# A change to a kernel

A Trainium2 kernel in raw Bass. Each change is traced through the code before it is run; then its result is given, and at the end why.

## The inputs

From the reference program:

~~~python
D_MODEL = 1024
BATCH = 1
SEQ = 256
DEPTH = 2
GRID_W = 64
CTX_LEN = 256
EPS = 1e-6
N_MOD = 9
DN_HEADS = 4
DN_HEAD_DIM = 128
DN_WIDTH = DN_HEADS * DN_HEAD_DIM
CONV_WIDTH = 3
DN_CHUNK = 64
DIFF_HEADS = 4
DIFF_QK_DIM = 64
DIFF_V_DIM = 2 * DIFF_QK_DIM
DIFF_WIDTH = DIFF_HEADS * DIFF_V_DIM
Q_BLOCK = 128
ROPE_BASE = 10000.0
RET_HEADS = 8
RET_KEY_DIM = D_MODEL // RET_HEADS
RET_VALUE_DIM = 2 * RET_KEY_DIM
RET_V_WIDTH = RET_HEADS * RET_VALUE_DIM
RET_CHUNK = 64
D_FF = 2816
N_AB_LAYERS = (DEPTH + 1) // 2
N_RET_LAYERS = DEPTH // 2
AB_SIZES = [DN_WIDTH] * 4 + [2 * DN_HEADS] * 2 + [DIFF_WIDTH] * 3
AB_IN = sum(AB_SIZES)
RET_SIZES = [RET_HEADS * RET_KEY_DIM] * 2 + [RET_V_WIDTH] * 2
RET_IN = sum(RET_SIZES)
kernel_name = "hybrid_deltanet_diffattn_retention_macaron_dit"
F32 = jnp.float32
~~~

The reference program's inputs, by name, type and shape:

~~~text
x: float32 [1, 256, 1024]
c: float32 [1, 1024]
ctx: float32 [1, 256, 1024]
c_ctx: float32 [1024]
ada_w: float32 [2, 1024, 9216]
ada_b: float32 [2, 9216]
norm_w: float32 [2, 3, 1024]
final_norm_w: float32 [1024]
ffn_w_in: float32 [2, 2, 1024, 5632]
ffn_w_out: float32 [2, 2, 2816, 1024]
ab_w_in: float32 [1, 1024, 3600]
ab_conv_w: float32 [1, 3, 1536]
dn_A_log: float32 [1, 2, 4]
dn_dt_bias: float32 [1, 2, 4]
dn_norm_w: float32 [1, 128]
diff_lambda: float32 [1, 4, 64]
diff_subln_w: float32 [1, 128]
ab_w_out: float32 [1, 1024, 1024]
ret_w_in: float32 [1, 1024, 6144]
ret_decay_logit: float32 [1, 2, 8]
ret_w_out: float32 [1, 2048, 1024]
~~~

## The kernel

This version passes the check below. Parts that the changes do not touch are left out, as marked.

~~~python
import math
import numpy as np
import concourse.bass as bass
from concourse import mybir
F32 = mybir.dt.float32
F32R = mybir.dt.float32r
BF16 = mybir.dt.bfloat16
ALU = mybir.AluOpType
ACT = mybir.ActivationFunctionType
AX = mybir.AxisListType
P = 128
D = 1024
KD = D // P
SEQ = 256
T = 2 * SEQ
NT = T // P
FF = 2816
NF = FF // P
FA, FB = 12, 10
# ... lines 20 to 23 left out
CTX, LAT = slice(0, SEQ), slice(SEQ, T)
NEG = -1.0e30
LEVELS = 7
C_ID, C_ONE, C_TRIF, C_TRIB, C_CUTF, C_CUTB = range(6)
# ... lines 28 to 37 left out
    tok = np.arange(SEQ)
# ... lines 39 to 58 left out
class Tally:
    def __init__(self, sem):
        self.sem, self.n, self.i, self.k = sem, 0, 0, 0
    def inc(self, instruction, by=1):
        instruction.then_inc(self.sem, by)
        self.n += by
    def now(self):
        return self.n + self.i * self.k
    def enter(self, i, k):
        self.i, self.k, self.at = i, k, self.n
    def wait_by(self, eng):
        eng.wait_ge(self.sem, self.now())
    def leave(self, rounds):
        assert self.n - self.at == self.k, (self.n, self.at, self.k)
        self.n = self.at + rounds * self.k
        self.i = self.k = 0
def stages(names):
    return {name: n + 1 for n, name in enumerate(names)}
def build(nc, a):
    sems = {}
    def sem(name):
        if name not in sems:
            sems[name] = nc.alloc_semaphore(name)
        return sems[name]
# ... lines 83 to 85 left out
    def put(name, shape, dt=F32, at=None):
        size = int(np.prod(shape[1:])) * (2 if dt == BF16 else 4)
        if at is None:
            at = cursor[0]
            cursor[0] += (size + 31) // 32 * 32
            assert cursor[0] <= end, (name, cursor[0], end)
        return nc.alloc_sbuf_tensor_at(name, shape, dt, offset=at), at
    x, _ = put("x", [P, KD, T])
    h_parts, at_h = put("h_parts", [P, 2, KD, T], F32R)
    h_lo, h_hi = h_parts[:, 0], h_parts[:, 1]
    first_squares, _ = put("first_squares", [P, KD, T], at=at_h)
    w_raw = [put(f"w_raw{i}", [P, 2048])[0] for i in range(2)]
    w_hi, w_lo = [None, None], [None, None]
    w_hi[0], at_ring = put("w_hi0", [P, 2048], F32R)
    w_lo[0], _ = put("w_lo0", [P, 2048], F32R)
    w_hi[1], _ = put("w_hi1", [P, 2048], F32R)
    w_lo[1], _ = put("w_lo1", [P, 2048], F32R)
    ada_w, at_ada = put("ada_w", [P, 2, D])
    silu_c, _ = put("silu_c", [P, 2, D])
    ada_product, _ = put("ada_product", [P, D], BF16)
    at_r = cursor[0]
    cursor[0] += 72 * 1024
    sil, at_sil = put("sil", [P, 2, T])
    prod, at_prod = put("prod", [P, 2, T])
    const, _ = put("const", [P, NCONST])
    mcol, _ = put("mcol", [P, 2, NADA])
    mbias, _ = put("mbias", [P, NADA])
    norm_g, _ = put("norm_g", [P, 7, KD])
    mod, _ = put("mod", [P, 6, 3, 2, KD])
    mod_tmp, _ = put("mod_tmp", [P, 2, KD])
    conv_w, _ = put("conv_w", [P, 12, 3])
    vecs, _ = put("vecs", [P, 8])
    gate_in, _ = put("gate_in", [P, 2, 32])
    small, _ = put("small", [P, 512])
    hid_parts, _ = put("hid_parts", [P, 2, FA, T], F32R, at=at_r)
    hid_lo, hid_hi = hid_parts[:, 0], hid_parts[:, 1]
    ada00, _ = put("ada00", [P, KD, 2, D], at=at_r)
    w_hi.append(put("w_hi2", [P, 2048], F32R, at=at_r + 56 * 1024)[0])
    w_lo.append(put("w_lo2", [P, 2048], F32R, at=at_r + 48 * 1024)[0])
    idle_tile, _ = put("idle_tile", [P, T], BF16, at=at_r + 64 * 1024)
    one_column, _ = put("one_column", [P, 1], at=at_r + 65 * 1024)
    c_cols = small[:, 440:440 + 2 * KD]
    KB = 1024
    dn, _ = put("dn", [P, 4, DNH, T], at=at_r)
    df, _ = put("df", [P, 2 * DFH, T], at=at_r + 32 * KB)
    df_v, _ = put("df_v", [P, NT, DFH, P], at=at_r + 56 * KB)
    df_o, _ = put("df_o", [P, NT, DFH, P], at=at_r + 64 * KB)
    k_tok, _ = put("k_tok", [P, NT, DNH, P], at=at_r + 32 * KB)
    v_tok, _ = put("v_tok", [P, NT, DNH, P], at=at_r + 40 * KB)
    k_sq, _ = put("k_sq", [P, NT, DNH, P], at=at_r + 48 * KB)
    q_sq, _ = put("q_sq", [P, DNH, T], at=at_r + 16 * KB)
# ... lines 137 to 139 left out
    for c in range(2):
        s0 = spots[10 * c:10 * c + 10]
# ... lines 142 to 155 left out
    levels, _ = put("levels", [P, LEVELS * P], at=at_ring + 28 * KB)
    g_rest, g_exps = (small[:, n:n + 64].rearrange("p (w n) -> p w n", w=2) for n in (160, 224))
    dn_o, _ = put("dn_o", [P, NT, DNH, P], at=at_r + 16 * KB)
    y_dn, _ = put("y_dn", [P, DNH, T], at=at_r)
    o_sq, _ = put("o_sq", [P, NT * DNH, P], at=at_r + 8 * KB)
    df_sq, _ = put("df_sq", [P, NT * DFH, P], at=at_r)
    y_df, _ = put("y_df", [P, DFH, T], at=at_h + 24 * KB)
    rq, _ = put("rq", [P, RH, SEQ], at=at_r)
    rk, _ = put("rk", [P, RH, T], at=at_r + 8 * KB)
    rv, _ = put("rv", [P, NT, 2 * D], at=at_r + 24 * KB)
    rg, _ = put("rg", [P, RH, 2, 256], at=at_r + 56 * KB)
    ry_span, _ = put("ry_span", [P, 4, 16, SEQ], F32R, at=at_r + 8 * KB)
    ry_parts = ry_span[:, 0:4:3]
    ry_lo, ry_hi = ry_span[:, 0], ry_span[:, 3]
    rc, _ = put("rc", [P, 8 * SEQ], at=at_ada)
    r_decay = [put(f"r_decay{i}", [P, 6 * P], at=(at_ada + 8 * KB, at_h)[i])[0] for i in range(2)]
# ... lines 172 to 177 stand in the diff
        return const[:, i * P:(i + 1) * P]
    ident, ones = c_(C_ID), c_(C_ONE)
    def over(ap, n):
        return ap.unsqueeze(1).to_broadcast([P, n, ap.shape[1]])
    def spread(ap, n):
        return ap.unsqueeze(2).to_broadcast([P, ap.shape[1], n])
    runs = []
# ... lines 185 to 199 stand in the diff
    run("diff", 6, 2048, tiles("w_ab", 0))
    run("ab", 1, D, lambda r: a["w_ab16"])
    run("conv", 6, 2048, tiles("w_ab", 6))
# ... lines 203 to 205 left out
    ffn_runs(2)
    run("retg", 8, 2048, tiles("w_ret_t", 0))
    run("retq", 4, 2048, tiles("w_ret", 0))
# ... lines 209 to 215 stand in the diff
    def walk(eng, name, body, tallies=(), skip=0, unrolled=False):
        _, s0, n, _, _ = R[name]
        looped = 0 if unrolled else (n - 2 - skip) // 2
        for r in range(skip):
            body(s0 + r, (s0 + r) % 2, r, ELEMS[s0 + r + 2])
        if looped >= 2:
            with eng.Fori(0, looped) as i:
                for t, k in tallies:
                    t.enter(i, k)
                for b in range(2):
                    r = skip + 2 * i + b
                    body(s0 + r, (s0 + skip + b) % 2, r, ELEMS[s0 + skip + b])
                for t, k in tallies:
                    t.leave(looped)
            first = skip + 2 * looped
        else:
            first = skip
        for r in range(first, n):
            s = s0 + r
            body(s, s % 2, r, ELEMS[s + 2] if s + 2 < STEPS else 0)
    raw_ready = [sem(f"raw_ready{i}") for i in range(2)]
    hi_ready = sem("hi_ready")
    lo_ready = sem("lo_ready")
    step_done = sem("step_done")
    acc_free = sem("acc_free")
# ... lines 241 to 243 left out
    hidden_lo = sem("hidden_lo")
# ... lines 245 to 247 left out
    root_done = sem("root_done")
    inverse_done = sem("inverse_done")
    rstd_done = sem("rstd_done")
# ... lines 251 to 256 left out
    ada_dot = sem("ada_dot")
    loaded = sem("loaded")
    c_silu = sem("c_silu")
# ... lines 260 to 266 stand in the diff
    for n in norms[1:]:
        squares_before[n] = count
        count += TAIL if n in SEAMS else KD
    seam_made, seam_placed, seam_squared = sem("seam_made"), sem("seam_placed"), sem("seam_squared")
    seam_summed, seam_rooted, seam_inverse, seam_spread = (sem(f"seam_{n}") for n in ("summed", "rooted", "inverse", "spread"))
# ... lines 272 to 278 left out
    ups_before = {}
    count = 0
    for j in range(4):
        for part, nf in (("a", FA), ("b", FB)):
# ... lines 283 to 285 left out
    ADA_START = 2 * KD
# ... lines 287 to 289 left out
    ada00_ready = [sem(f"ada00_ready{k}") for k in range(KD)]
    idle_set, even_squared, odd_squared = sem("idle_set"), sem("even_squared"), sem("odd_squared")
    pair_summed = sem("pair_summed")
# ... lines 293 to 298 stand in the diff
        def scale_and_shift(k):
            sp.dma_start(first_weights(k), a["ada00"][k]).then_inc(ada00_ready[k], 16)
        sp.dma_start(c_cols, a["c_cols"]).then_inc(c_cols_loaded, 16)
        for i in range(KD // 2):
            sp.dma_start(x[:, 2 * i:2 * i + 2], a["xT"][:, 2 * i:2 * i + 2]).then_inc(x_loaded[i], 16)
        weights(0)
        scale_and_shift(0)
        sp.dma_start(silu_c[:, 0, :], a["c_ctx"].partition_broadcast(P)).then_inc(c_loaded, 16)
        sp.dma_start(silu_c[:, 1, :], a["c"][0, :].partition_broadcast(P)).then_inc(c_loaded, 16)
# ... lines 308 to 311 left out
        for name, s0, n, elems, source in runs:
            def load(s, slot, r):
                sp.wait_ge(lo_ready, s - 1)
                src = source(r)
                sp.dma_start(w_raw[slot][:, 0:elems], src).then_inc(raw_ready[slot], 16)
            first = 2 if s0 == 0 else 0
            m = (n - first) // 2
            if m >= 2:
                with sp.Fori(0, m) as i:
                    for b in range(2):
                        load(s0 + first + 2 * i + b, (s0 + first + b) % 2, first + 2 * i + b)
# ... lines 323 to 333 stand in the diff
            if wait:
                pool.wait_ge(ada_dot, 2 * t - 2)
            index = t - ADA_START
# ... lines 337 to 339 left out
        for dst, key in ((conv_w[:], "conv_w"), (vecs[:, 0:1], "dn_norm"), (vecs[:, 1:2], "subln")):
            pool.dma_start(dst, a[key]).then_inc(loaded, 16)
        pool.dma_start(const[:, 2 * P:], a["const"][:, 2 * P:]).then_inc(loaded, 16)
        pool.dma_start(gate_in[:, 0, :], a["a_log"][0, :].partition_broadcast(P)).then_inc(loaded, 16)
        pool.dma_start(gate_in[:, 1, :], a["dt_bias"][0, :].partition_broadcast(P)).then_inc(loaded, 16)
        pool.dma_start(small[:, 0:16], a["ret_decay"][0, :].partition_broadcast(P)).then_inc(loaded, 16)
        pool.dma_start(small[:, 64:320], a["lam"][0, :].partition_broadcast(P)).then_inc(loaded, 16)
# ... lines 347 to 356 left out
        pool_retention(pool)
    S_U3, S_RO = R["up3a"][1], R["retout"][1]
    for n, at in enumerate((24, 40)):
# ... lines 360 to 367 stand in the diff
        if freed is not None:
            act.wait_ge(step_done, freed)
        elif not (isinstance(s, int) and s < 3):
            act.wait_ge(step_done, s - 1)
        act.activation(w_hi[parts_of(s, slot)][:, 0:elems], w_raw[slot][:, 0:elems], ACT.Copy).then_inc(hi_ready, 1)
    def act_up(act, name, cols):
        n = cols.stop - cols.start
        u0 = ups_before[name] - ups_before["up3a"]
        def body(s, slot, r, ahead):
            act.wait_ge(step_done, s + 1)
            if cols == LAT:
                act.activation(sil[:, slot, :].rearrange("p (u t) -> p u t", u=2), ps[:, 2 * slot:2 * slot + 2, CTX],
                               ACT.Copy).then_inc(lat_copied, 1)
            else:
# ... lines 382 to 399 stand in the diff
        return 0 if norm == "n00" else KD // 2 + whole.index(norm) - 1
    def act_square(act, norm, r, slot, cols):
        n = cols.stop - cols.start
# ... lines 403 to 405 left out
        act.activation(out, x[:, bass.ds(r, 1), cols].rearrange("p a n -> p (a n)"),
                       ACT.Square).then_inc(sq_ready, 1)
    warm_root, _ = put("warm_root", [P, 1])
    warmed = sem("warmed")
    SEAM = (NRM, NRM + 1)
    def act_down_norm(act, name, norm, cols):
        s0 = R[name][1]
        def body(s, slot, r, ahead):
            if norm in SEAMS and isinstance(r, int) and r >= TAIL:
                if r == TAIL:
                    act_seam(act, norm, s0 + TAIL)
                return
            if isinstance(r, int) and r == KD - 1:
                act.activation(warm_root[:], vecs[:, 2:3], ACT.Sqrt).then_inc(warmed, 1)
            if ahead and norm == "n12" and isinstance(r, int) and r >= KD - 2:
                split_hi(act, s + 2, slot, ahead, freed=S_RO)
            elif ahead:
                split_hi(act, s + 2, slot, ahead)
            act.wait_ge(acc_free, s + 3)
            act_square(act, norm, r, slot, cols)
        walk(act, name, body, skip=2)
    def scaled_part(c, cols):
        return (prod[:, 0, cols], prod[:, 1, cols], sil[:, 1, cols], sil[:, 0, cols])[c % 4]
    def act_seam(act, norm, s6):
# ... lines 430 to 437 left out
        def root(half):
            t = token_tiles(SEAMS[norm][half])
            act.wait_ge(seam_summed, done + half + 1)
            act.activation(norm_columns(norm, 0, 0)[:, t.start:t.stop], ps[:, SEAM[half], t.start:t.stop], ACT.Sqrt,
                           bias=vecs[:, 2:3], scale=1.0 / D).then_inc(seam_rooted, 1)
# ... lines 443 to 464 left out
        cols = SEAMS[norm][half]
# ... lines 466 to 468 left out
    def act_root(act, norm, t0, scale):
        k = norms.index(norm)
        act.wait_ge(ssq_done, sums_before(norm) + (KD // 2 if norm == "n00" else 1))
        act.activation(norm_columns(norm, t0, 0), ps[:, NRM, t0:NT], ACT.Sqrt, bias=vecs[:, 2:3],
                       scale=scale).then_inc(root_done, 1)
    def act_modulate(act, norm):
        k, base_c = norms.index(norm), chunks_before[norm]
        def one(c, b):
            act.wait_ge(normed, base_c + c + 1)
            if norm == "n00":
# ... lines 479 to 483 left out
                act.activation(mod[:, 0, 1, :, c], mcol[:, :, c] if c else ps[:, 5, 2:4], ACT.Identity,
                               bias=mbias[:, c:c + 1]).then_inc(first_mod, 1)
# ... lines 486 to 488 left out
            for st, cols in live(norm):
                last = act.activation(sil[:, b, cols], prod[:, b, cols], ACT.Identity,
                                      bias=mod[:, k, 1, st, bass.ds(c, 1)], scale=mod[:, k, 0, st, bass.ds(c, 1)])
# ... lines 492 to 506 left out
        for c in range(KD):
            act.wait_ge(normed, base_c + c + 1)
            act.activation(h_hi[:, c, LAT], scaled_part(c, LAT), ACT.Identity,
                           bias=mod[:, k, 1, 1, c:c + 1]).then_inc(h_hi_done, 1)
# ... lines 511 to 515 left out
        return ((1, LAT),) if norm in ("n12", "fin") else ((0, CTX), (1, LAT))
    ALL = slice(0, T)
    def scalar_program(act):
        act.dma_start(const[:, 0:2 * P], a["const"][:, 0:2 * P]).then_inc(const_loaded, 16)
        act.dma_start(mbias[:], a["mbias"]).then_inc(mod_loaded, 16)
        act.dma_start(norm_g[:], a["norm_g"]).then_inc(mod_loaded, 16)
        act.wait_ge(sem("eps_set"), 1)
        act.activation(warm_root[:], vecs[:, 2:3], ACT.Sqrt).then_inc(warmed, 1)
        for r in range(0, KD, 2):
            act.wait_ge(x_loaded[r // 2], 16)
            act.activation(first_squares[:, r], x[:, r], ACT.Square).then_inc(even_squared, 1)
# ... lines 527 to 544 left out
        act_up(act, "up2a", ALL)
        act_plain(act, "down2a")
        act_up(act, "up2b", ALL)
        act_down_norm(act, "down2b", "n11", ALL)
# ... lines 549 to 560 stand in the diff
        dve.tensor_tensor(w_lo[parts_of(s, slot)][:, 0:elems], w_raw[slot][:, 0:elems],
                          w_hi[parts_of(s, slot)][:, 0:elems].bitcast(F32), ALU.subtract).then_inc(lo_ready, 1)
    def ada_tile(dve, t, slot):
        dve.wait_ge(ada_ready[slot], 8 * (t - ADA_START - slot) + 16)
# ... lines 565 to 570 left out
    def dve_up(dve, name, cols, ada):
        u0, t0 = ups_before[name], ada_next[0]
        n = cols.stop - cols.start
        def body(s, slot, r, ahead):
            if cols == LAT:
                dve.wait_ge(lat_copied, u0 - ups_before["up3a"] + r + 1)
                parts = sil[:, slot, :].rearrange("p (u t) -> p u t", u=2)
                dve.tensor_tensor(parts, ps[:, 2 * slot:2 * slot + 2, LAT], parts, ALU.add).then_inc(acc_free, 1)
# ... lines 579 to 581 left out
                dve.wait_ge(hidden_lo, u0 + r - 1)
                dve.tensor_tensor(prod[:, slot, 0:n], sil[:, slot, 0:n], sil[:, slot, n:2 * n], ALU.mult) \
                   .then_inc(lat_product, 1)
            else:
                dve.wait_ge(silu_done, u0 + r + 1)
                if not (isinstance(r, int) and u0 + r < 2):
                    dve.wait_ge(hidden_lo, u0 + r - 1)
                dve.tensor_tensor(prod[:, slot, 0:n], sil[:, slot, 0:n], ps[:, 2 * slot + 1, cols], ALU.mult) \
                   .then_inc(acc_free, 1)
# ... lines 591 to 593 left out
            dve.tensor_tensor(hid_lo[:, bass.ds(r, 1), cols].rearrange("p a n -> p (a n)"), prod[:, slot, 0:n],
                              hid_hi[:, bass.ds(r, 1), cols].rearrange("p a n -> p (a n)").bitcast(F32),
                              ALU.subtract).then_inc(hidden_lo, 1)
            for q in range(ada):
                ada_tile(dve, t0 + ada * r + q, (t0 + q) % 2)
        walk(dve, name, body, skip=2)
        ada_next[0] += ada * R[name][2]
    def dve_down(dve, name, norm_gate, streams, ada, norm=None):
        k, t0 = norms.index(norm_gate), ada_next[0]
        total = streams[-1][1].stop - streams[0][1].start
        def body(s, slot, r, ahead):
            if norm and not (isinstance(r, int) and (r < 2 or norm in SEAMS and r > TAIL)):
                dve.wait_ge(sq_ready, squares_before[norm] + r)
                dve.wait_ge(sq_added, adds_before(norm) + r - 2)
                dve.tensor_tensor(sil[:, 0, 0:total], sil[:, 0, 0:total], prod[:, 1 - slot, 0:total], ALU.add) \
                   .then_inc(sq_added, 1)
            if not (norm in SEAMS and isinstance(r, int) and r >= TAIL):
                dve.wait_ge(step_done, s + 1)
            if norm in SEAMS and isinstance(r, int) and r >= TAIL:
                if r == TAIL:
                    dve_seam(dve, norm, k, s)
                return
            parts = streams if streams is BOTH else ((1, CTX), (1, LAT))
            for n, (st, cols) in enumerate(parts):
                xc = x[:, bass.ds(r, 1), cols if streams is BOTH else LAT].rearrange("p a n -> p (a n)")
                if n and streams is not BOTH:
                    order_v.inc(last)
                    order_v.wait_by(dve)
                last = dve.scalar_tensor_tensor(out=xc, in0=ps[:, 2 * slot, cols],
                                                scalar=mod[:, k, 2, st, bass.ds(r, 1)], in1=xc,
                                                op0=ALU.mult, op1=ALU.add)
            last.then_inc(acc_free, 1)
            if ahead:
                split_lo(dve, s + 2, slot, ahead)
            if ada:
                ada_tile(dve, t0 + r, (t0 + slot + R[name][1]) % 2)
        walk(dve, name, body, skip=2 if norm else 0, tallies=() if streams is BOTH else ((order_v, 2),))
        ada_next[0] += R[name][2] if ada else 0
# ... lines 632 to 644 left out
        def inverse(half):
            t = token_tiles(SEAMS[norm][half])
            dve.wait_ge(seam_rooted, done + half + 1)
            dve.reciprocal(norm_columns(norm, 0, 8)[:, t.start:t.stop], norm_columns(norm, 0, 0)[:, t.start:t.stop]) \
               .then_inc(seam_inverse, 1)
        def scale(half, c):
            dve_seam_scale(dve, norm, half, c, s6)
# ... lines 652 to 685 left out
        cols = SEAMS[norm][half]
# ... lines 687 to 698 left out
        cols = SEAMS[norm][half]
# ... lines 700 to 712 left out
        order_v.inc(dve.scalar_tensor_tensor(out=mod[:, k, 0], in0=mod_tmp[:], scalar=1.0,
                                             in1=over(norm_g[:, k, :], 2), op0=ALU.add, op1=ALU.mult))
        dve.tensor_tensor(mod[:, k, 1], mcol[:, :, t:t + KD], bias(0), ALU.add).then_inc(mod_ready, 1)
        order_v.wait_by(dve)
    def dve_gate(dve, norm):
        k = norms.index(norm)
        t = 3 * KD * k + 2 * KD
        dve.wait_ge(ada_dot, 2 * (t + KD))
        order_v.inc(dve.tensor_tensor(mod_tmp[:], mcol[:, :, t:t + KD], over(mbias[:, t:t + KD], 2), ALU.add))
        order_v.wait_by(dve)
        order_v.inc(dve.tensor_scalar(mod[:, k, 2], mod_tmp[:], 1.0 if k % 3 == 1 else 0.5, None, ALU.mult))
        order_v.wait_by(dve)
    def norm_columns(norm, t0, at):
        first = 320 + 16 * norms.index(norm) + at
        return small[:, first + t0:first + NT]
    def dve_inverse(dve, norm, t0):
        dve.wait_ge(root_done, whole.index(norm) + 1)
        dve.reciprocal(norm_columns(norm, t0, 8), norm_columns(norm, t0, 0)).then_inc(inverse_done, 1)
    def dve_modulate(dve, norm):
        base_c, cols = chunks_before[norm], streams_of(norm)
# ... lines 733 to 753 left out
    ONLY = ((1, LAT),)
    def vector_program(dve):
        dve.memset(vecs[:, 2:3], EPS).then_inc(sem("eps_set"), 1)
        dve.memset(vecs[:, 3:4], 0.0).then_inc(sq_added, 1)
        for slot in range(2):
# ... lines 759 to 806 left out
        dve.memset(vecs[:, 6:7], 0.0).then_inc(ada_dot, 2 * ADA_START)
# ... lines 808 to 829 left out
        dve_up(dve, "up2b", ALL, 0)
        dve_mod(dve, "n11")
        dve_down(dve, "down2b", "n10", BOTH, 0, norm="n11")
# ... lines 833 to 853 stand in the diff
            lo = w_lo[slot][:, off + k * P:off + (k + 1) * P]
            pe.matmul(out, lo, rhs_hi(k), start=first and k == 0, stop=False)
            pe.matmul(out, hi, rhs_lo(k), start=False, stop=False)
            mm = pe.matmul(out, hi, rhs_hi(k), start=False, stop=last and k == nk - 1)
        return mm
    def pe_ready(pe, s):
        pe.wait_ge(lo_ready, s + 1)
        pe.wait_ge(acc_free, s + 1)
    def joint_products(pe, out, slot, off, parts, start, stop):
        pe.matmul(out, w_hi[slot][:, off:off + P], parts, start=start, stop=stop, skip_group_check=True)
        return pe.matmul(out[:, LAT], w_lo[slot][:, off:off + P], parts[:, 1], start=False, stop=stop,
# ... lines 865 to 871 stand in the diff
                if cols == LAT:
                    mm = joint_products(pe, ps[:, 2 * slot + u, :], slot, u * D + k * P, h_parts[:, :, k, LAT],
                                        k == 0, k == KD - 1)
# ... lines 875 to 884 left out
        mm.then_inc(step_done, 1)
    def pe_last_pairs(pe):
        for n in range(KD + 1):
            for i, k in ((0, n + 1), (1, n)) if n else ((0, 0), (0, 1), (1, 0)):
# ... lines 889 to 892 left out
                pe.wait_ge(h_lo_done, chunks_before["n12"] + k + 1)
# ... lines 894 to 896 left out
                if k == KD - 1:
                    mm.then_inc(step_done, 1)
    def pe_pairs(pe, name, cols, norm=None):
        def body(s, slot, r, ahead):
            if norm in SEAMS and isinstance(r, int) and r < 2:
                if r == 0:
                    pe_seam_pairs(pe, name, norm, s - 2)
                return
# ... lines 905 to 917 stand in the diff
                           start=r == 0 and t == t0, stop=r == KD - 1, skip_group_check=True)
        return mm
    def pe_seam_sum(pe, norm, half, s6, part):
        cols, bank = SEAMS[norm][half], SEAM[half]
        if part == 0:
            pe.wait_ge(sq_added, adds_before(norm) + TAIL - 1)
        pe.wait_ge(seam_squared, 4 * seam_before[norm] + 2 * half + part + 1)
# ... lines 925 to 931 left out
    def pe_seam_spread(pe, norm, half):
        cols, inverse = SEAMS[norm][half], norm_columns(norm, 0, 8)
# ... lines 934 to 938 left out
    def pe_seam_pairs(pe, name, norm, s6):
        s0 = R[name][1]
        for half, cols in enumerate(SEAMS[norm]):
# ... lines 942 to 956 left out
        for _ in range(n):
            pe.matmul(ps[:, 7, :], idle_tile[:, 0:P], idle_tile[:], start=True, stop=True)
    def pe_first_pairs(pe):
        def narrow(n, w):
            for k in range(KD):
                mm = pe.matmul(ps[:, 5 + n % 2, 2 * w:2 * w + 2], first_weights(n)[:, w, k * P:(k + 1) * P],
                               c_cols[:, 2 * k:2 * k + 2], start=k == 0 and w == 0, stop=k == KD - 1,
                               skip_group_check=True)
            return mm
        def scale(n):
            pe.wait_ge(ada00_ready[n], 16)
            if n >= 2:
                pe.wait_ge(first_mod, n - 1)
            narrow(n, 0).then_inc(scale_made, 1)
# ... lines 971 to 1004 left out
    def pe_down(pe, name, nk, parts, cols, norm=None, up=None, t0=0, ready=None, joined=0, begun=None):
        s0 = R[name][1]
        def half_chunk(i, half, between=lambda k: None):
            slot, cols = (s0 + TAIL + i) % 2, SEAMS[norm][half]
            for k in range(nk):
                lo, hi = (parts(k)[:, n, cols] for n in range(2))
# ... lines 1011 to 1017 left out
        def tail(pe):
# ... lines 1019 to 1023 left out
            def first(k):
# ... lines 1025 to 1029 left out
        def first_two(s):
            for k, i in [(k, i) for k in range(joined) for i in range(2)] + \
# ... lines 1032 to 1039 left out
                if k == nk - 1:
                    mm.then_inc(step_done, 1)
        def body(s, slot, r, ahead):
# ... lines 1043 to 1055 left out
            if up and isinstance(r, int) and r == 0:
                pe.wait_ge(hidden_lo, up - 1)
            for k in range(nk):
                if up and isinstance(r, int) and r == 0 and k == nk - 1:
                    pe.wait_ge(hidden_lo, up)
# ... lines 1061 to 1067 left out
                lo, hi = parts(k)[:, 0], parts(k)[:, 1]
                pe.matmul(ps[:, 2 * slot, cols], wlo, hi, start=k == 0, stop=False)
                pe.matmul(ps[:, 2 * slot, cols], whi, lo, start=False, stop=False)
                mm = pe.matmul(ps[:, 2 * slot, cols], whi, hi, start=False, stop=k == nk - 1)
            mm.then_inc(step_done, 1)
        walk(pe, name, body, skip=2)
# ... lines 1074 to 1079 stand in the diff
        pe.wait_ge(inverse_done, whole.index(norm) + 1)
        inverse = norm_columns(norm, 0, 8)
        for t in range(t0, NT):
# ... lines 1083 to 1088 stand in the diff
            pe_pairs(pe, name, cols, norm=of if part == "a" else None)
            pe_down(pe, f"down{j}{part}", nf, lambda k: hid_parts[:, :, k, cols], cols,
                    norm=norm if part == "b" else None, up=ups_before[name] + nf, t0=t0)
    def tensor_program(pe):
# ... lines 1093 to 1115 left out
        pe_ffn(pe, 1, ALL, "n02", "n10", 0)
        pe_ffn(pe, 2, ALL, "n10", "n11", 0)
        pe_ret(pe)
# ... lines 1119 to 1126 stand in the diff
    ab_turned, ab_placed = sem("ab_turned"), sem("ab_placed")
    gates, _ = put("gates", [P, 12, 32])
    ab_tok, G_Y, G_ABS, G_EXP, G_S, G_S2, G_POLY, G_OUT = (gates[:, n, :] for n in range(8))
    log_decay, beta, g_tmp = gates[:, 8, :], gates[:, 9, :], gates[:, 10, :]
    ab_raw, _ = put("ab_raw", [P, NT, 16])
# ... lines 1132 to 1135 left out
    attn_s, _ = put("attn_s", [P, 6])
    attn_n, _ = put("attn_n", [P, 4, 8])
# ... lines 1138 to 1161 left out
        order_v.inc(dve.scalar_tensor_tensor(out=p, in0=p, scalar=1.0, in1=s, op0=ALU.add, op1=ALU.mult))
        order_v.inc(dve.tensor_scalar(ab, y, 0.0, None, ALU.max))
        order_v.wait_by(dve)
        order_v.inc(dve.scalar_tensor_tensor(out=out, in0=p, scalar=2.0, in1=ab, op0=ALU.mult, op1=ALU.add))
# ... lines 1166 to 1177 left out
    def pe_diff_values(pe, s, slot, half):
        pe.wait_ge(lo_ready, s + 1)
        for t in range(NT):
            for kc in range(KD // 2):
                k = KD // 2 * half + kc
                hi, lo = (w[slot][:, kc * 512:(kc + 1) * 512] for w in (w_hi, w_lo))
                tokens = slice(t * P, (t + 1) * P)
# ... lines 1185 to 1343 left out
        act.activation(k_root, k_sum, ACT.Sqrt, bias=vecs[:, 2:3]).then_inc(k_rooted, 1)
# ... lines 1345 to 2000 left out
    def dve_ab(dve):
        def body(s, slot, r, ahead):
# ... lines 2003 to 2022 left out
    tables_ready, decays_ready = sem("tables_ready"), sem("decays_ready")
    lg, _ = put("lg", [P, 32])
    rs, _ = put("rs", [P, 2, 6])
    r_exps, r_decayed = sem("ret_exps"), sem("ret_decayed")
    r_scores, r_weighed, r_mixed = sem("ret_scores"), sem("ret_weighed"), sem("ret_mixed")
    r_squared, r_rooted, r_inverse, r_scaled = (sem(f"ret_{n}") for n in ("squared", "rooted", "inverse", "scaled"))
    r_turned, r_hi, r_lo = (sem(f"ret_{n}") for n in ("turned", "hi", "lo"))
# ... lines 2030 to 2033 left out
    def head_slots(eng, body, first=0):
# ... lines 2035 to 2038 left out
    S_RG, S_RV = R["retg"][1], R["retv"][1]
    COS_R, SIN_R = rc[:, 6 * SEQ:7 * SEQ], rc[:, 7 * SEQ:8 * SEQ]
    def windows(decay):
        return bass.AP(tensor=decay.tensor, offset=decay.offset, ap=[decay.ap[0], [P, 2], [1, SEQ]])
# ... lines 2043 to 2048 stand in the diff
        first = 2 * ((S_RV + t // 2) % 2)
        return first + t % 2 if r // 2 % 2 == 0 else 4 + t
    def token_products(pe, out, slot, r, kc, tokens):
        k = KD // 2 * (r % 2) + kc
        hi, lo = (w[slot][:, kc * 512:(kc + 1) * 512] for w in (w_hi, w_lo))
# ... lines 2054 to 2056 left out
    def retout_products(pe, i, first, last):
        slot = (S_RO + i) % 2
# ... lines 2059 to 2063 left out
        if last == 16:
            mm.then_inc(step_done, 1)
    def retout_two(pe):
        for part in ((0, 12, 14), (1, 0, 3), (0, 14, 16), (1, 3, 16)):
            retout_products(pe, *part)
    def pe_ret(pe):
        def gate_body(s, slot, r, ahead):
            pe.wait_ge(lo_ready, s + 1)
            if r == 0:
                pe.wait_ge(acc_free, s + 1)
            elif r % 2 == 0:
                pe.wait_ge(acc_free, s)
# ... lines 2076 to 2109 left out
        def body(h, b, has):
# ... lines 2111 to 2220 left out
    def dve_ret(dve):
# ... lines 2222 to 2268 left out
        def body(h, b, has):
# ... lines 2270 to 2280 left out
            if has(1):
# ... lines 2282 to 2288 left out
                for part in range(2):
                    last = dve.scalar_tensor_tensor(out=r_probs[1 - b][:, 512 * part:512 * (part + 1)]
# ... lines 2291 to 2317 left out
def lay_out(x, c, ctx, c_ctx, ada_w, ada_b, norm_w, final_norm_w, ffn_w_in, ffn_w_out, ab_w_in, ab_conv_w,
# ... lines 2319 to 2328 left out
    tokens = np.concatenate([ctx[0], x[0]], axis=0)
# ... lines 2330 to 2333 left out
    return {
# ... lines 2335 to 2337 left out
        "ada00": np.stack([columns(ada_w[0, :, D:2 * D], KD),
                           np.concatenate([columns(ada_w[0, :, 0:D], KD)[:1],
                                           ada_w[0, :, 0:D].T.reshape(KD, P, D)[1:]])], axis=2),
        "c_cols": np.stack([c_ctx.reshape(KD, P), c.reshape(KD, P)], axis=-1).transpose(1, 0, 2).reshape(P, 2 * KD),
# ... lines 2342 to 2348 stand in the diff
        "w_ret": pairs(ret_w_in[0][:, 0:2 * D], 16),
        "w_ret_t": np.concatenate([in_tokens(ret_w_in[0][:, 4 * D:6 * D]), in_tokens(ret_w_in[0][:, 2 * D:4 * D])]),
        "w_ret_out": columns(ret_w_out[0], KD),
# ... lines 2352 to 2357 left out
def kernel(**inputs):
    from concourse import bacc
    from concourse.bass_utils import run_bass_kernel_spmd
    arrays = {k: np.ascontiguousarray(v) for k, v in lay_out(**{k: np.asarray(v) for k, v in inputs.items()}).items()}
    nc = bacc.Bacc("TRN2", target_bir_lowering=False, num_devices=1)
# ... lines 2363 to 2370 stand in the diff
~~~

## The check

Each version is built for the chip and then run in the instruction-level simulator with its race detector on. The run must end, and the outputs must be finite and agree with the reference within bounds. A version can fail by a data race, a semaphore race, a deadlock, NaN or inf, wrong values, a read of memory that it has not written, or a refusal by the build. The simulator fills memory that was never written with NaN and refuses most reads of bytes that still belong to an earlier tile.

## Change 1, to the kernel above

~~~diff
--- before.py
+++ after.py
@@ -172,6 +172,11 @@
     r_back = [put(f"r_back{i}", [P, 6 * P], at=(at_ada + 11 * KB, at_h + 4 * KB)[i])[0] for i in range(2)]
     r_probs = [put(f"r_probs{i}", [P, 4 * SEQ], at=(at_sil, at_h + 20 * KB)[i])[0] for i in range(2)]
     r_square, _ = put("r_square", [P, 2 * SEQ], at=at_h + 28 * KB)
+    x_rows, _ = put("x_rows", [P, 2, D], at=at_ada)
+    gate_row, _ = put("gate_row", [P, D], at=at_ada + 8 * KB)
+    fin_row, _ = put("fin_row", [P, D], at=at_ada + 14 * KB)
+    y_row, _ = put("y_row", [P, 512], at=at_h)
+    fin_stat = small[:, 64:80]
     ps = nc.alloc_psum_tensor("ps", [P, 8, 512], F32)
     NRM = 4
     def c_(i):
@@ -185,15 +190,15 @@
     def run(name, n, elems, source):
         s0 = sum(r[2] for r in runs)
         runs.append((name, s0, n, elems, source))
-    def ffn_runs(j):
+    def ffn_runs(j, downs=None):
         def up(f0):
             return lambda r: a["w_up"][j, bass.ds(f0 + r, 1)].rearrange("a p n -> (a p) n")
         def down(f0, nf):
             return lambda r: a["w_down"][j, bass.ds(r, 1), :, f0 * P:(f0 + nf) * P].rearrange("a p n -> (a p) n")
-        run(f"up{j}a", FA, 2048, up(0))
-        run(f"down{j}a", KD, FA * P, down(0, FA))
-        run(f"up{j}b", FB, 2048, up(FA))
-        run(f"down{j}b", KD, FB * P, down(FA, FB))
+        downs = downs or [("a", KD, FA * P, down(0, FA)), ("b", KD, FB * P, down(FA, FB))]
+        for (part, n, elems, source), f0, nf in zip(downs, (0, FA), (FA, FB)):
+            run(f"up{j}{part}", nf, 2048, up(f0))
+            run(f"down{j}{part}", n, elems, source)
     def tiles(key, t0):
         return lambda r: a[key][bass.ds(t0 + r, 1)].rearrange("a p n -> (a p) n")
     ffn_runs(0)
@@ -209,7 +214,9 @@
     run("retk", 4, 2048, tiles("w_ret", 4))
     run("retv", 8, 2048, tiles("w_ret_t", 8))
     run("retout", KD, 2048, tiles("w_ret_out", 0))
-    ffn_runs(3)
+    def down_rows(r0):
+        return lambda r: a["w_down_rows"][bass.ds(r0 + r, 1)].rearrange("a p n -> (a p) n")
+    ffn_runs(3, [("a", FA // 2, 2048, down_rows(0)), ("b", FB // 2, 2048, down_rows(FA // 2))])
     R = {r[0]: r for r in runs}
     STEPS = sum(r[2] for r in runs)
     ELEMS = [r[3] for r in runs for _ in range(r[2])]
@@ -260,7 +267,7 @@
     norms = ["n00", "n01", "n02", "n10", "n11", "n12", "fin"]
     TAIL = KD - 2
     SEAMS = {"n01": (CTX, LAT), "n02": (CTX, LAT), "n10": (CTX, LAT), "n11": (LAT, CTX)}
-    whole = [n for n in norms if n not in SEAMS]
+    whole = [n for n in norms if n not in SEAMS and n != "fin"]
     chunks_before = {n: KD * i for i, n in enumerate(whole)}
     seam_before = {n: i for i, n in enumerate(SEAMS)}
     squares_before, count = {"n00": 0}, 0
@@ -293,6 +300,12 @@
     def first_weights(k):
         return ada00[:, KD - 1 - k]
     scale_made, first_dot, first_mod = sem("scale_made"), sem("first_dot"), sem("first_mod")
+    S_D3, S_U3B, S_END = R["down3a"][1], R["up3b"][1], R["down3b"][1] + FB // 2
+    rows_turned, rows_copied, piece_done, piece_added = (sem(n) for n in ("rows_turned", "rows_copied", "piece_done", "piece_added"))
+    means_made, row_weighed, rows_scaled = (sem(n) for n in ("means_made", "row_weighed", "rows_scaled"))
+    PIECES = ((0, 0, 512), (0, 512, 1024), (1, 0, 512), (1, 512, 768), (1, 768, 1024))
+    def evictions(s):
+        return s + 1 - (FA // 2 if isinstance(s, int) and s >= S_U3B else 0)
     def sp_program(sp):
         def weights(k):
             sp.dma_start(w_raw[k][:, 0:ELEMS[k]], runs[0][4](k)).then_inc(raw_ready[k], 16)
@@ -323,11 +336,10 @@
                 first += 2 * m
             for r in range(first, n):
                 load(s0 + r, (s0 + r) % 2, r)
-        for half in range(2):
-            chunks = slice(half * KD // 2, (half + 1) * KD // 2)
-            sp.wait_ge(sem("out_ready"), half + 1)
-            sp.dma_start(a["out"][:, chunks], x[:, chunks, LAT]).then_inc(sem("out_stored"), 16)
-        sp.wait_ge(sem("out_stored"), 32)
+        for tok, cols in ((0, slice(0, D)), (1, slice(D // 2, D))):
+            sp.wait_ge(rows_scaled, tok + 1)
+            sp.dma_start(a["out"][tok, :, cols], x_rows[:, tok, cols]).then_inc(sem("out_stored"), 16)
+        sp.wait_ge(sem("out_stored"), 48)
     ADA_BEFORE_DN = ADA_START + 60 + 2
     def pool_program(pool):
         def tile(t, slot, wait=True):
@@ -360,8 +372,8 @@
         w_hi.append(put(f"w_hi{3 + n}", [P, 2048], F32R, at=at_r + at * KB)[0])
         w_lo.append(put(f"w_lo{3 + n}", [P, 2048], F32R, at=at_r + (at + 8) * KB)[0])
     def parts_of(s, slot):
-        if isinstance(s, int) and s in (2, S_U3, S_U3 + 1):
-            return 2 if s == 2 else 3 + s - S_U3
+        if isinstance(s, int) and s in (2, S_U3, S_U3 + 1, S_END - 1):
+            return 3 + s - S_U3 if s in (S_U3, S_U3 + 1) else 2
         return slot
     def split_hi(act, s, slot, elems, freed=None):
         act.wait_ge(raw_ready[slot], 8 * (s - slot) + 16)
@@ -382,18 +394,55 @@
                 act.activation(sil[:, slot, 0:n], ps[:, 2 * slot, cols], ACT.Silu).then_inc(silu_done, 1)
             if ahead and not (isinstance(s, int) and s in (0, S_U3)):
                 split_hi(act, s + 2, slot, ahead)
-            act.wait_ge(acc_free, s + 3)
+            act.wait_ge(acc_free, evictions(s) + 2)
             if cols == LAT:
                 act.activation(sil[:, slot, 0:n], sil[:, slot, 0:n], ACT.Silu).then_inc(silu_done, 1)
                 act.wait_ge(lat_product, u0 + r + 1)
             act.activation(hid_hi[:, bass.ds(r, 1), cols].rearrange("p a n -> p (a n)"), prod[:, slot, 0:n],
                            ACT.Copy).then_inc(hidden_hi, 1)
+            if name == "up3a" and 2 <= r <= 5:
+                act_copy_rows(act, r - 1)
         walk(act, name, body, unrolled=cols == LAT, skip=2 if name == "up0a" else 0)
+    def act_copy_rows(act, n):
+        if n < 3:
+            bank, first, last = ((7, 0, 512), (6, 512, 768), (4, 768, 1024))[n]
+            act.wait_ge(rows_turned, (3, 3, 6)[n])
+            dst = x_rows[:, 1, 0:512] if n == 0 else x_rows[:, :, first:last]
+            src = ps[:, bank, :] if n == 0 else ps[:, bank, :].rearrange("p (t f) -> p t f", t=2)
+        else:
+            half = n - 3
+            act.wait_ge(rows_turned, 4 + half)
+            dst, src = gate_row[:, 512 * half:512 * (half + 1)], ps[:, 5 + 2 * half, :]
+        act.activation(dst, src, ACT.Copy).then_inc(rows_copied, 1)
     def act_plain(act, name):
         def body(s, slot, r, ahead):
             if ahead:
                 split_hi(act, s + 2, slot, ahead)
         walk(act, name, body)
+    def act_down_rows(act):
+        split_hi(act, S_END - 3, (S_END - 3) % 2, 2048)
+        split_hi(act, S_END - 2, (S_END - 2) % 2, 2048)
+        split_hi(act, S_END - 1, (S_END - 1) % 2, 2048, freed=S_D3)
+        act.activation(warm_root[:], vecs[:, 2:3], ACT.Sqrt).then_inc(warmed, 1)
+        means, order = 0, Tally(means_made)
+        for n, (tok, first, last) in enumerate(PIECES):
+            act.wait_ge(piece_added, n + 1)
+            order.inc(act.activation(sil[:, n % 2, 0:last - first], x_rows[:, tok, first:last], ACT.Square,
+                                     accum_out=fin_stat[:, n:n + 1]))
+            order.wait_by(act)
+            bias = fin_stat[:, 4 + means:5 + means] if first else vecs[:, 2:3]
+            if last == D:
+                act.activation(fin_stat[:, 8 + tok:9 + tok], fin_stat[:, n:n + 1], ACT.Sqrt, bias=bias,
+                               scale=1.0 / D).then_inc(root_done, 1)
+            else:
+                means += 1
+                order.inc(act.activation(fin_stat[:, 4 + means:5 + means], fin_stat[:, n:n + 1], ACT.Identity,
+                                         bias=bias, scale=1.0 / D))
+        act.wait_ge(row_weighed, 1)
+        act.wait_ge(inverse_done, len(whole) + 2)
+        order.inc(act.activation(x_rows[:, 1, 0:512], y_row[:], ACT.Copy, scale=fin_stat[:, 11:12]))
+        order.wait_by(act)
+        act.dma_start(a["out"][1, :, 0:512], x_rows[:, 1, 0:512]).then_inc(sem("out_stored"), 16)
     def adds_before(norm):
         return 1 + sum(TAIL - 1 if n in SEAMS else KD - 2 for n in norms[1:norms.index(norm)])
     def sums_before(norm):
@@ -549,12 +598,12 @@
         act_ret(act)
         act_down_norm(act, "retout", "n12", LAT)
         act_root(act, "n12", 2, 1.0 / D)
+        act_copy_rows(act, 0)
         act_modulate(act, "n12")
         act_up(act, "up3a", LAT)
         act_plain(act, "down3a")
         act_up(act, "up3b", LAT)
-        act_down_norm(act, "down3b", "fin", LAT)
-        act_root(act, "fin", 2, 1.0 / D)
+        act_down_rows(act)
     order_v = Tally(sem("vector_order"))
     def split_lo(dve, s, slot, elems):
         dve.wait_ge(hi_ready, s + 1)
@@ -833,21 +882,49 @@
         dve_ret(dve)
         dve_gate(dve, "n11")
         dve_mod(dve, "n12")
+        dve_gate(dve, "n12")
         dve_down(dve, "retout", "n11", ONLY, 0, norm="n12")
+        dve.wait_ge(rows_turned, 1)
+        dve.tensor_copy(x_rows[:, 0, 0:512], ps[:, 5, :])
         dve_inverse(dve, "n12", 2)
         dve_modulate(dve, "n12")
-        dve_gate(dve, "n12")
         dve_up(dve, "up3a", LAT, 0)
-        dve_down(dve, "down3a", "n12", ONLY, 0)
+        for q in range(FA // 2):
+            split_lo(dve, S_D3 + q + 2, (S_D3 + q) % 2, 2048)
         dve_up(dve, "up3b", LAT, 0)
-        dve_down(dve, "down3b", "n12", ONLY, 0, norm="fin")
-        dve_inverse(dve, "fin", 2)
-        dve.wait_ge(rstd_done, len(whole))
-        for c in range(KD):
-            last = dve.scalar_tensor_tensor(out=x[:, c, LAT], in0=x[:, c, LAT], scalar=norm_g[:, 6, c:c + 1],
-                                            in1=ps[:, NRM, LAT], op0=ALU.mult, op1=ALU.mult)
-            if c % (KD // 2) == KD // 2 - 1:
-                last.then_inc(sem("out_ready"), 1)
+        for q in range(FB // 2 - 2):
+            split_lo(dve, S_END - 3 + q, (S_END - 3 + q) % 2, 2048)
+        dve_pieces(dve)
+    def dve_pieces(dve):
+        def piece(n):
+            tok, first, last = PIECES[n]
+            tmp = prod[:, n % 2, 0:last - first]
+            dve.wait_ge(piece_done, n + 1)
+            order_v.inc(dve.tensor_tensor(tmp, ps[:, 4 + 2 * tok + first // 512, first % 512:first % 512 + last - first],
+                                          gate_row[:, first:last], ALU.mult))
+            order_v.wait_by(dve)
+            dve.tensor_tensor(x_rows[:, tok, first:last], x_rows[:, tok, first:last], tmp, ALU.add) \
+               .then_inc(piece_added, 1)
+        def inverse(tok):
+            dve.wait_ge(root_done, len(whole) + tok + 1)
+            dve.reciprocal(fin_stat[:, 10 + tok:11 + tok], fin_stat[:, 8 + tok:9 + tok]).then_inc(inverse_done, 1)
+        def scale(tok, half):
+            cols = slice(512 * half, 512 * (half + 1))
+            dve.wait_ge(inverse_done, len(whole) + tok + 1)
+            return dve.scalar_tensor_tensor(out=x_rows[:, tok, cols], in0=x_rows[:, tok, cols],
+                                            scalar=fin_stat[:, 10 + tok:11 + tok], in1=fin_row[:, cols],
+                                            op0=ALU.mult, op1=ALU.mult)
+        dve.wait_ge(rows_copied, 5)
+        piece(0)
+        piece(1)
+        dve.wait_ge(tables_ready, 32)
+        inverse(0)
+        scale(0, 0)
+        for n in range(2, 5):
+            piece(n)
+        scale(0, 1).then_inc(rows_scaled, 1)
+        inverse(1)
+        scale(1, 1).then_inc(rows_scaled, 1)
     def products(pe, out, slot, off, nk, rhs_hi, rhs_lo, first=True, last=True):
         for k in range(nk):
             hi = w_hi[slot][:, off + k * P:off + (k + 1) * P]
@@ -865,7 +942,7 @@
                          skip_group_check=True)
     def pair_products(pe, s, slot, cols, norm=None, freed=None):
         pe.wait_ge(lo_ready, s + 1)
-        pe.wait_ge(acc_free, s + 1 if freed is None else freed)
+        pe.wait_ge(acc_free, evictions(s) if freed is None else freed)
         for k in range(KD if norm else 0):
             pe.wait_ge(h_lo_done, chunks_before[norm] + k + 1)
             for u in range(2):
@@ -905,13 +982,14 @@
             if norm == "n12" and isinstance(r, int) and r < 2:
                 if r == 0:
                     pe_last_pairs(pe)
+                    pe_turn_rows(pe, 4, ((0, 6), (0, 7), (1, 6), (1, 7)))
                 return
             if norm == "n00" and isinstance(r, int) and r < 2:
                 if r == 0:
                     pe_first_pairs(pe)
                 return
             pair_products(pe, s, slot, cols, norm if isinstance(r, int) and r == 0 else None)
-        walk(pe, name, body, skip=4 if norm == "n00" else 2)
+        walk(pe, name, body, skip=4 if norm == "n00" else 2, unrolled=name == "up3b")
     def pe_ssq(pe, norm, r, squares, t0):
         for t in range(t0, NT):
             mm = pe.matmul(ps[:, NRM, t:t + 1], squares[:, (t - t0) * P:(t - t0 + 1) * P], ones[:, 0:1],
@@ -1074,6 +1152,10 @@
         if norm and norm not in SEAMS:
             pe.wait_ge(sq_added, adds_before(norm) + KD - 2)
             pe_ssq(pe, norm, 0, sil[:, 0], t0)
+            if norm == "n12":
+                pe_turn_rows(pe, 5, [(0, c) for c in range(4)])
+                pe_turn_rows(pe, 6, ((0, 4), (0, 5), (1, 4), (1, 5)))
+                pe_turn_rows(pe, 7, [(1, c) for c in range(4)])
             pe.wait_ge(sq_ready, squares_before[norm] + KD)
             pe_ssq(pe, norm, KD - 1, prod[:, (s0 + KD - 1) % 2], t0).then_inc(ssq_done, 1)
     def pe_rstd(pe, norm, t0):
@@ -1083,6 +1165,58 @@
             mm = pe.matmul(ps[:, NRM, t * P:(t + 1) * P], inverse[:, t:t + 1].to_broadcast([P, P]), ident,
                            start=True, stop=True)
         mm.then_inc(rstd_done, 1)
+    def pe_turn_rows(pe, bank, tiles):
+        for n, (tok, c) in enumerate(tiles):
+            mm = pe.transpose(ps[:, bank, n * P:(n + 1) * P], x[:, c, SEQ + tok * P:SEQ + (tok + 1) * P], ident)
+        mm.then_inc(rows_turned, 1)
+    def pe_spread_gate(pe):
+        for half in range(2):
+            if half == 0:
+                pe.wait_ge(inverse_done, whole.index("n12") + 1)
+            else:
+                pe.wait_ge(rows_copied, 1)
+            for c in range(4):
+                column = mod[:, norms.index("n12"), 2, 1, 4 * half + c:4 * half + c + 1]
+                mm = pe.matmul(ps[:, 5 + 2 * half, c * P:(c + 1) * P], column.to_broadcast([P, P]), ident,
+                               start=True, stop=True)
+            mm.then_inc(rows_turned, 1)
+    def row_products(pe, s, k, tok, first, last, start, stop):
+        slot, kh = parts_of(s, s % 2), 2 * (s - S_D3 if s < S_U3B else s - R["down3b"][1]) + k
+        tokens = slice(SEQ + tok * P, SEQ + (tok + 1) * P)
+        out = ps[:, 4 + 2 * tok + first // 512, first % 512:first % 512 + last - first]
+        hi, lo = (w[slot][:, k * D + first:k * D + last] for w in (w_hi, w_lo))
+        pe.matmul(out, hid_hi[:, kh, tokens], lo, start=start, stop=False, skip_group_check=True)
+        pe.matmul(out, hid_lo[:, kh, tokens], hi, start=False, stop=False, skip_group_check=True)
+        return pe.matmul(out, hid_hi[:, kh, tokens], hi, start=False, stop=stop, skip_group_check=True)
+    def pe_down_rows(pe, part):
+        name = f"down3{part}"
+        _, s0, n, _, _ = R[name]
+        if part == "a":
+            pe.wait_ge(rows_copied, 5)
+        for r in range(n if part == "a" else n - 2):
+            pe.wait_ge(lo_ready, s0 + r + 1)
+            pe.wait_ge(hidden_lo, ups_before[f"up3{part}"] + 2 * r + 2)
+            for k in range(2):
+                for tok in range(2):
+                    for half in range(2):
+                        mm = row_products(pe, s0 + r, k, tok, 512 * half, 512 * (half + 1),
+                                          part == "a" and r == 0 and k == 0, False)
+            mm.then_inc(step_done, 1)
+        if part == "a":
+            return
+        pe.wait_ge(hidden_lo, ups_before["up3b"] + FB)
+        for n, (tok, first, last) in enumerate(PIECES):
+            for s in range(S_END - 2, S_END):
+                if n == 0:
+                    pe.wait_ge(lo_ready, s + 1)
+                for k in range(2):
+                    mm = row_products(pe, s, k, tok, first, last, False, s == S_END - 1 and k == 1)
+            mm.then_inc(piece_done, 1)
+    def pe_ffn_last(pe):
+        pe_pairs(pe, "up3a", LAT, norm="n12")
+        pe_down_rows(pe, "a")
+        pe_pairs(pe, "up3b", LAT)
+        pe_down_rows(pe, "b")
     def pe_ffn(pe, j, cols, of, norm, t0):
         for part, nf in (("a", FA), ("b", FB)):
             name = f"up{j}{part}"
@@ -1119,8 +1253,8 @@
         pe_down(pe, "retout", 16, lambda k: ry_parts[:, :, k, :], LAT, norm="n12", t0=2,
                 begun=retout_two)
         pe_rstd(pe, "n12", 2)
-        pe_ffn(pe, 3, LAT, "n12", "fin", 2)
-        pe_rstd(pe, "fin", 2)
+        pe_spread_gate(pe)
+        pe_ffn_last(pe)
     dnf = dn[:].rearrange("p a h t -> p (a h) t")
     S_AB = R["ab"][1]
     S_Z_END = R["about"][1]
@@ -2043,6 +2177,11 @@
     def pool_retention(pool):
         pool.wait_ge(ada_dot, 2 * NADA)
         pool.dma_start(rc[:], a["ret_tables"]).then_inc(tables_ready, 16)
+        pool.wait_ge(tables_ready, 16)
+        pool.dma_start(fin_row[:], a["fin_g"][0, :].partition_broadcast(P)).then_inc(tables_ready, 16)
+        pool.wait_ge(tables_ready, 32)
+        pool.wait_ge(piece_added, 3)
+        pool.tensor_tensor(y_row[:], x_rows[:, 1, 0:512], fin_row[:, 0:512], ALU.mult).then_inc(row_weighed, 1)
     def gate_bank(r):
         return 2 * ((S_RG + r // 2) % 2)
     def value_bank(r, t):
@@ -2342,7 +2481,9 @@
         "mbias": ada_b.reshape(NADA, P).T,
         "norm_g": np.concatenate([norm_w.reshape(6, D), final_norm_w[None]]).reshape(7, KD, P).transpose(2, 0, 1),
         "w_up": ffn_w_in.reshape(4, KD, P, 2, NF, P).transpose(0, 4, 2, 3, 1, 5).reshape(4, NF, P, 2 * D),
-        "w_down": ffn_w_out.reshape(4, NF, P, KD, P).transpose(0, 3, 2, 1, 4).reshape(4, KD, P, FF),
+        "w_down": ffn_w_out.reshape(4, FF, D)[:3].reshape(3, NF, P, KD, P).transpose(0, 3, 2, 1, 4).reshape(3, KD, P, FF),
+        "w_down_rows": ffn_w_out.reshape(4, FF, D)[3].reshape(NF // 2, 2, P, D).transpose(0, 2, 1, 3).reshape(NF // 2, P, 2 * D),
+        "fin_g": final_norm_w.reshape(1, D),
         "w_ab": np.concatenate([pairs(w_qk, 8), w_v, pairs(w[:, 0:2048], 16)]),
         "w_ab16": columns(np.pad(w[:, 2048:2064], ((0, 0), (0, P - 16)), mode="wrap"), 1)[0],
         "w_ab_out": columns(np.concatenate([ab_w_out[0][512:], ab_w_out[0][:512]]), KD),
@@ -2363,8 +2504,8 @@
     aps = {}
     for name, v in arrays.items():
         aps[name] = nc.dram_tensor(f"in_{name}", v.shape, mybir.dt.from_np(v.dtype), kind="ExternalInput").ap()
-    aps["out"] = nc.dram_tensor("out_y", (P, KD, SEQ), F32, kind="ExternalOutput").ap()
+    aps["out"] = nc.dram_tensor("out_y", (2, P, D), F32, kind="ExternalOutput").ap()
     build(nc, aps)
     r = run_bass_kernel_spmd(nc, [{f"in_{k}": v for k, v in arrays.items()}], core_ids=[0])
     got = r.results[0]["out_y"]
-    return got.transpose(2, 1, 0).reshape(1, SEQ, D)
+    return got.reshape(1, SEQ, D)
~~~

### Trace

1. Hunks in order.
 - New SBUF: x_rows at_ada (8 KiB), gate_row at_ada+8K (4 KiB), fin_row at_ada+14K (4 KiB), y_row at_h (2 KiB), fin_stat = small[:,64:80].
 - ffn_runs takes `downs`. Run 3 has down3a with 6 steps and down3b with 5, each of 2048 elements.
 - "fin" leaves `whole`. New semaphores and PIECES; `evictions(s)` subtracts 6 from S_U3B on.
 - SP output becomes row stores. parts_of sends S_END-1 to slot 2.
 - act_up, act_copy_rows, act_down_rows; the scalar, vector and tensor programs.
 - pe_turn_rows, pe_spread_gate, row_products, pe_down_rows. The Pool loads fin_row and computes y_row. The host layout changes.

2. Steps. up3a has 12, down3a 6, up3b 10, down3b 5. Let U = S_U3; then S_D3 = U+12, S_U3B = U+18, down3b = U+28, S_END = U+33. Row elements: 2 k-blocks × 1024 = 2048. w_down_rows is (11,128,2048), 6+5 tiles, and `down_rows(6)` starts the second run. ELEMS is 2048 on all of these, so `ahead` fits.

3. Are lo_ready and hi_ready counted once per step? split_lo in dve_up follows `ahead`. up3a covers splits to U+13; the loop `S_D3+q+2`, q 0..5, covers U+14..U+19. dve_up "up3b" (r 0..9, s = U+18..U+27) would split U+20..U+29. Then `S_END-3+q` for q 0..2 covers U+30..U+32. ACT: up3a to U+13, act_plain down3a U+14..U+19, up3b U+20..U+29, act_down_rows U+30, U+31, U+32. Both match. Slot of U+30 is (S_END-3)%2, right by parity.

4. step_done counts. down3a increments 6, up3b 10, down3b n-2 = 3, so the total reaches S_END-2 = U+31. split_hi for s waits step_done ≥ s-1: U+30 needs U+29, meaning step U+28 done; U+31 needs U+30, step U+29 done. Step U+32 uses `freed=S_D3`, buffer 2 at at_r+56K (hi) and at_r+48K (lo). Who lives there? hid_parts spans 2·12·512·4 = 48 KiB from at_r, ending at +48K. w_hi3/lo3 sit at +24K/+32K and w_hi4/lo4 at +40K/+48K for steps U and U+1. So w_lo2 overlaps w_lo4, read at step U+1; freed=S_D3 means steps through U+11 are done. That closes it.

5. hid_hi overlap with w3/w4: index r, 4 KiB each per part; LAT columns. This is unchanged from before.

6. raw ring: SP waits lo_ready ≥ s-1, unchanged. U+32's raw slot has U+30 split first. Closed.

7. acc_free. Previously each down step added one. Now 6 are dropped, and the last five are not awaited. evictions(s) = s+1 for up3a; for s = U+18, 13+U, the count after U+12 increments in up3a, with base offset 1: before, pe_ready at s waits s+1, so step s-2 is evicted. At U+18, U+13 means evictions through index s' = U+11 minus one: the two-slot rule gives up3a step U+10 evicted, whose slot matches (U+18 even offset). act waits evictions(s)+2 = previously s+3. At U+18: U+15, the count after its own eviction. Base: act s+3 is own eviction, total through s is s+3 evictions. At U+11 total is U+14; U+18 makes U+15. Consistent. up3b is unrolled on PE, so s is an int there; act_up and dve_up are unrolled for LAT.

8. PSUM banks. up uses 0..3. Row outputs use 4+2·tok+half, banks 4..7. Turned rows: bank 5 (tok0 first half), 6 (c 4,5), 7 (tok1 first half), written inside retout's tail after pe_ssq of NRM=4. The turns read x chunks 0..5 for n12. Are those final? The preceding wait is sq_added ≥ adds+6, the sum through chunk 6's square, since body r adds the square of r-1 and the last in-walk r=7 adds square 6. ACT squares chunk 6 after acc_free for that step, so x chunks 0..6 are evicted. Were banks 5..7 free? retout uses banks 2·slot, 0 and 2; pe_ret's uses of 4..7 are partly omitted, but retout's operands derive from those results and come through ACT/DVE first.

9. Bank 4: does pe_turn_rows(4, c 6,7) collide with rstd readers? pe_last_pairs comes first, and it waits for h_lo_done of all eight n12 chunks, so ps NRM reads by dve_modulate are past. x chunk 7: ssq of square 7 was awaited. Closed.

10. rows_turned order: PE gives bank5=1, 6=2, 7=3; then pe_spread_gate gives 4 (bank 5) and 5 (bank 7); then bank 4 gives 6. Gate half 0 overwrites bank 5 after DVE's tensor_copy; its wait inverse_done ≥ n12 follows that copy on DVE, whose queue is in order. Is issue order completion? The reciprocal completes after the copy, as the Trainium skill has a VectorE engine queue strict FIFO with the next op held by the pipe drain. Half 1 waits rows_copied 1, ACT's copy of bank 7. Closed.

11. ACT's copies: n=0 waits 3, bank 7 to x_rows[:,1,0:512]. The others run at up3a r=2..5 as n=1..4: bank 6 (wait 3), bank 4 (wait 6), gate halves (waits 4, 5). Five in all. Source of n=1: [p,t,f] with t=2, f=256, from tiles (0,4),(0,5),(1,4),(1,5); right. PE down3a waits rows_copied 5 before banks 4..7 restart. Does PE reach bank 6 first? The wait is before. ACT's r=5 needs PE only to r=5 or 6. No cycle.

12. SBUF at at_ada: rc is 8 KiB there, and r_decay0 at +8K (3 KiB), r_back0 at +11K (3 KiB), up to +14K. ada_w is 8 KiB and silu_c follows, 16 KiB, and ada_product is 2 KiB, ending +18K. fin_row at +14K..+18K overlays silu_c's tail and ada_product. Pool loads it after ada_dot ≥ 2·NADA, when all ada products are done. x_rows overlays rc, read by retention's q/k rotation and its decays, complete before retout's products. gate_row overlays r_decay0/r_back0, used by DVE and ACT for retention, likewise upstream. DVE's own copy to x_rows waits rows_turned, upstream of everything through PE.

13. tables_ready: a reader of rc in the left-out lines waits presumably 16; Pool waits 16 before the second DMA, so that threshold cannot be met by mixed increments. DVE waits 32 before fin_row; Pool too.

14. y_row at at_h: h_lo chunk 0 held there, read by up3b. Pool writes after piece_added ≥ 3, which follows piece_done 3, after PE's up3b. h at_h also r_decay1, long dead. Closed.

15. fin_stat small[:,64:80]: lam was loaded at 64:320, consumed in layer 0; g_rest/g_exps at 160+. norm_columns start at 320. c_cols at 440. No clash is printed.

16. hidden_lo waits: `ups_before[up3a]+2r+2`, rows 2r and 2r+1 done. For up3b, hid slots 0.. are overwritten while down3a reads? act's hid_hi write at up3b r=0 follows DVE's product, following PE's step U+18, which follows down3a on PE in order. Closed. The int index kh: down3b gives 2·(s-(U+28))+k, 0..9, matching FB=10.

17. PE down3b runs r=0..2, then PIECES with s = U+31, U+32, lo_ready U+32 and U+33. Buffers are slot (U+31)%2 and 2. Each piece closes with stop. start only at down3a r=0, k=0, hence each bank is started once per half; halves lie in distinct banks. Pieces 3 and 4 share bank 7, 512:768 and 768:1024: out columns 0:256 and 256:512. PE writes piece 4 in bank 7 while DVE reads piece 3 in bank 7?

18. Question: is that a bank conflict? piece(3) on DVE waits piece_done ≥ 4, incremented by the last matmul of piece 3; PE goes straight on to piece 4's matmuls (tok=1, columns 768..1024, bank 4+2+1=7). PE issues 2·2·3 = 12 matmuls of 256 columns there with no wait. DVE's `tensor_tensor(tmp, ps[:, 7, 0:256], gate_row...)` starts when piece_done reaches 4 and prior DVE work ends. Prior DVE work: piece 2, released by piece_done 3. Piece 3 on PE is 12 matmuls of 256, several µs at fp32 operands; DVE's piece 2 takes two ops of 512, about 1.4 µs. So DVE is likely waiting when piece 4 runs. The bytes are disjoint, yet the Trainium skill states that two engines on one bank × quadrant raise PSUM_COLLISION even at disjoint columns.

19. Does passing code do a similar thing? dve_up LAT reads ps[:,2·slot:2·slot+2] after the step finishes. Earlier seam code splits CTX/LAT halves into separate banks SEAM = (4,5), which suggests banks are kept apart. In pe_first_pairs, `narrow` alternates banks 5 + n%2 while ACT reads, again apart. In half_chunk lines the banks are left out. The check lists a PSUM bank conflict only through the forecast's data race class; the simulator's rule must see both accesses unordered.

20. Remaining: act_down_rows biases. Piece 0 bias EPS, writes stat 5; piece 1 uses 4+1 =5, root to 8. Piece 2 writes 6, piece 3 bias 5+... 4+1=5 at means=1 for piece 2: first=0, so EPS; means becomes 2, writes 6. Piece 3 uses 6, writes 7; piece 4 uses 7, root 9. Is the Identity write awaited? `order.wait_by` in the next piece covers it. root_done: whole is now (n00, n12), so len+1=3. Good. The SP store total is 48 with ACT's one. scale(0,0) is unsignalled, but the later scale(0,1) increments rows_scaled in order on VectorE.

21. Forecast. Counts, slots, and buffer reuse close. The one open place is bank 7: DVE's read of piece 3 against PE's unsynchronised writes of piece 4, with no printed line ordering them. That is a bank conflict expected on the natural schedule.

Verdict before the run: it fails with a data race (chance of passing: 30 in 100).

### Result

The version failed with a data race.

~~~text
PsumBankConflict: PSUM bank conflict (core 0): DVE READ(ps) and the earlier PE WRITE(ps) both use PSUM bank 7, partitions 0-31, and nothing orders them: the earlier instruction is PE instruction #9362 and engine DVE is only synchronized with PE instructions through #9350.
Prior Instruction I-15536 :  PE Matmult out=[dt.float32@ps_set+3840:[[4096, 128], [1, 256]]] in=[dt.float32r@w_hi2_75_set+1792:[[2048, 128], [1, 256]], dt.float32r@hid_parts_73_set+11136:[[12288, 128], [1, 128]]] start_tensor_calc=False stop_tensor_calc=True tile_size=(128, 128) tile_position=(0, 0)  update:S[piece_done]++1
Current Instruction I-7225 : DVE TensorTensor wait:S[piece_done]>=4 out=[dt.float32@prod_62_set+512:[[1024, 128], [1, 256]]] in=[dt.float32@ps_set+3584:[[4096, 128], [1, 256]], dt.float32@gate_row_133_set+512:[[1024, 128], [1, 256]]] op=AluOpType.mult  update:S[vector_order]++1
~~~

## Trying a fix

Steps 17 and 18 found this fault: DVE's read at ps_set+3584 is piece 3, the PE write at +3840 ends piece 4, both in bank 7. `piece_done` at 4 orders PE through #9350, not #9362. DVE's piece 3 must wait for both column groups.

~~~diff
--- before.py
+++ after.py
@@ -900,5 +900,5 @@
             tok, first, last = PIECES[n]
             tmp = prod[:, n % 2, 0:last - first]
-            dve.wait_ge(piece_done, n + 1)
+            dve.wait_ge(piece_done, len(PIECES) if n == 3 else n + 1)
             order_v.inc(dve.tensor_tensor(tmp, ps[:, 4 + 2 * tok + first // 512, first % 512:first % 512 + last - first],
                                           gate_row[:, first:last], ALU.mult))
~~~

With `piece_done` at 5, piece 4's last matmul is finished before DVE reads bank 7 for piece 3. Pieces 0 to 2 lie in banks 4 to 6, which PE has left. PE waits for nothing from DVE between pieces, so no cycle arises, and no semaphore total or statistic column moves. What remains is a fault hidden in the row epilogue: its scratch reuse, the Pool product or left-out lines. The printed orders there appear closed. Chance of passing: 84 in 100.

The patched version passed the check.

The patched version passed; it was not run on a chip. The run confirms that waiting for `piece_done` 5 clears the conflict and that the forecast's feared hidden fault did not show. The patch cures the fault: DVE's reads of bank 7 for pieces 3 and 4 now follow PE's last write there. It gives up the overlap of DVE's piece 3 with PE's piece 4, but keeps five pieces. Another place is PE: wait for `piece_added` 4 before piece 4.

## Why change 1 failed

The deciding rule is in the Trainium skill's PSUM page and in the message: order is per bank and quadrant, not per byte. That page says that accesses which overlap in time raise `PSUM_COLLISION` even at disjoint columns, and that the colliding readers mostly get wrong data, so a chip would meet this fault whenever the two overlap (not run). Before the change, `pe_down` on down3a and down3b alternated banks 0 and 2 through `2 * slot`, and DVE read a step's bank after its `step_done`.

The trace in hindsight. The forecast was right. Step 18 decided it, with the bank, the 12 matmuls and the disjoint-column rule all correct. False words: step 7, "base offset 1": its own total of s+3 after s+1 steps gives 2. Step 7, "act_up and dve_up are unrolled for LAT": only `act_up` passes `unrolled`; `dve_up` ends in `walk(dve, name, body, skip=2)`, which loops, though nothing printed there uses `evictions`. Step 5, "4 KiB each per part": one row of `hid_parts` is 512 × 4 bytes, 2 KiB per part. Step 18, "at fp32 operands": `w_hi`, `w_lo` and `hid_parts` are F32R, and "several µs" is a guess the finding does not need. Step 20, "piece 3 bias 5": `means` is 2 there, so column 6, which the same step then states. Step 10, "next op held by the pipe drain", is too broad: the Vector page says an op that is not held starts earlier. Steps 8, 12, 13 and 15 rest partly on left-out lines; step 13 says "presumably". The patched version, which keeps those lines, clears them in the simulator only.

To carry over. When a change splits an output so that one part is consumed while the next is still produced, compute each part's PSUM bank: parts at disjoint columns of one bank, in the same 32-partition quadrants, still need an order between the TensorE writes and the reader.
